# A change to a kernel

A Trainium2 kernel in raw Bass. Each change is traced through the code before it is run; then its result is given, and at the end why.

## The inputs

From the reference program:

~~~python
D_MODEL = 1024
BATCH = 1
SEQ = 512
DEPTH = 1
D_MIX = D_MODEL
ATTN_WIDTH = D_MIX // 2
HEAD_DIM = 64
N_HEADS = ATTN_WIDTH // HEAD_DIM
CONV_WIDTH = D_MIX - ATTN_WIDTH
CONV_GROUPS = CONV_WIDTH // HEAD_DIM
CONV_K = 31
D_IN = 3 * ATTN_WIDTH + N_HEADS + 2 * CONV_WIDTH
D_FF = int(math.ceil((8 * D_MODEL / 3) / 256) * 256)
Q_BLOCK = 128
N_MOD = 6
EPS = 1e-6
DEPTH_2 = 2
N_A_LAYERS = DEPTH_2 // 2
N_B_LAYERS = DEPTH_2 - N_A_LAYERS
M_EXPAND = 2
M_D_INNER = M_EXPAND * D_MODEL
M_HEADDIM = 64
M_HEADS = M_D_INNER // M_HEADDIM
M_GROUPS = 4
M_D_STATE = 128
M_D_CONV = 4
M_CHUNK = 128
M_CONV_DIM = M_D_INNER + 2 * M_GROUPS * M_D_STATE
M_IN_DIM = 2 * M_D_INNER + 2 * M_GROUPS * M_D_STATE + M_HEADS
SB_HEAD_DIM = 64
SB_HEADS = D_MODEL // SB_HEAD_DIM
SB_WIDTH = SB_HEADS * SB_HEAD_DIM
SB_BLOCK = 128
_drawn_inputs = setup_inputs
def setup_inputs(seed=0):
    out = dict(first_inputs(seed))
    for name, value in second_inputs(seed + 1).items():
        if name != "x":
            out[name + "_2"] = value
    return out
def setup_inputs(seed=0):
    import zlib
    import numpy as np
    out = dict(_drawn_inputs(seed))
    spreads = {}
    factors = {'conv_b': 8.0,
     'conv_ln_g': 3.706,
     'conv_ln_b': 8.0,
     'mix_pre_g': 2.847,
     'mix_post_g': 3.576,
     'ffn_pre_g': 2.721,
     'ffn_post_g': 4.053,
     'ada_b': 3.491,
     'ada_b_2': 4.789,
     'norm_g_2': 2.669,
     'm_conv_b_2': 8.0,
     'm_d_2': 11.914,
     'm_norm_g_2': 4.145,
     'kv_ada_b_2': 8.0,
     'kv_norm_g_2': 8.0}
    for name, (base, spread) in spreads.items():
        noise = np.random.default_rng([zlib.crc32(name.encode()), seed]).standard_normal(out[name].shape)
        drawn = base * np.exp(spread * noise) if base else spread * noise
        out[name] = __import__('jax').numpy.asarray(drawn.astype(out[name].dtype))
    for name, factor in factors.items():
        out[name] = (out[name] * factor).astype(out[name].dtype)
    return out
~~~

## The kernel

This version passes the check below. Parts that the changes do not touch are left out, as marked.

~~~python
from contextlib import ExitStack
import numpy as np
import concourse.bass as bass
from concourse import mybir
F32 = mybir.dt.float32
F32R = mybir.dt.float32r
ALU = mybir.AluOpType
ACT = mybir.ActivationFunctionType
AX = mybir.AxisListType
P = 128
S = 512
TB = S // P
D = 1024
KT = D // P
# ... lines 15 to 34 left out
FIRST = {}
# ... lines 36 to 56 left out
def at(c, i):
    return c + 2 * i
# ... lines 59 to 69 left out
def build(nc, x_in, panels, ada, vecs, cst, w_f, w_dt, x_kept, ac_rows, out):
    ctx = ExitStack()
    with ctx:
        def sem(name):
            return ctx.enter_context(nc.semaphore(name))
# ... lines 75 to 85 left out
        wlo = sbuf(ctx, "wlo", [P, 2, 16, P], F32R)
# ... lines 87 to 96 left out
        ps = ctx.enter_context(nc.psum_tensor("ps", [P, 8, S], F32))
# ... lines 98 to 109 left out
        hi_split = sem("hi_split")
        lo_split = sem("lo_split")
        panels_used = sem("panels_used")
        pair_free = [sem("pair_free0"), sem("pair_free1")]
# ... lines 114 to 128 left out
        def load_panel(e, c, i):
            if c + (0 if isinstance(i, int) else 0) >= 2 or not isinstance(i, int):
                e.wait_ge(lo_split, at(c - 1, i))
            e.dma_start(raw[:, c % 2, :, :].rearrange("p t n -> p (t n)"),
                        panels[at(c, i)]).then_inc(w_landed[c % 2], 16)
        def load_ada(e, c, i):
            if c >= ADA_POOL + 2 or not isinstance(i, int):
                e.wait_ge(acc_ready, at(c - 1, i))
            e.dma_start(ada_raw[:, c % 2, :, :].rearrange("p k n -> p (k n)"),
                        ada[at(c, i)]).then_inc(ada_landed[c % 2], 16)
        def split_hi(e, c, i):
            e.wait_ge(w_landed[c % 2], (c // 2 + i + 1) * 16)
            if c >= 2 or not isinstance(i, int):
                e.wait_ge(panels_used, at(c - 1, i))
            e.activation(whi[:, c % 2, :, :], raw[:, c % 2, :, :], ACT.Copy).then_inc(hi_split, 1)
        def split_lo(e, c, i):
            e.wait_ge(hi_split, at(c + 1, i))
            e.tensor_tensor(wlo[:, c % 2, :, :], raw[:, c % 2, :, :], whi[:, c % 2, :, :].bitcast(F32),
                            ALU.subtract).then_inc(lo_split, 1)
        def ada_reduce(e, c, i, sums=None):
# ... lines 149 to 153 left out
            for width, before, done in ((4, ada_mul, ada_add), (2, ada_add, ada_add2), (1, ada_add2, acc_ready)):
                e.wait_ge(before, at(c + 1 - ADA_POOL, i))
                if width == 1 and sums is None:
                    e.wait_ge(mod_done, at(c - 1, i))
                part = ada_raw[:, c % 2, 0:width, :]
                e.tensor_tensor((ada_acc[:, c % 2, :] if sums is None else sums).unsqueeze(1) if width == 1 else part, part,
                                ada_raw[:, c % 2, width:2 * width, :], ALU.add).then_inc(done, 1)
        def ada_columns(e, c, i):
            e.wait_ge(acc_ready, at(c + 1, i))
# ... lines 163 to 167 left out
        def ada_rows(pe, n, c, src, bank, col=0, apart=2):
# ... lines 169 to 171 left out
            for half in range(2):
                for g in range(TB):
                    k = 2 * g + half
                    mm = pe.matmul(ps[32 * g:32 * g + 32, bank, col:col + 256], cs[:, which, k:k + 1].to_broadcast([P, 32]),
                                   src[:, k, :], start=half == 0, stop=half == 1, skip_group_check=True)
            mm.then_inc(rows_done, 1)
        def ada_keep(act, n, bank, col=0):
# ... lines 179 to 182 left out
        def ada_turn(pe, n, c, bank=MODB):
# ... lines 184 to 186 left out
                               start=True, stop=True)
            mm.then_inc(mod_done, 1)
        def read_mod(e, a0, a1, bank=MODB):
            e.wait_ge(mod_done, a1)
            lo, hi = 2 * a0, 2 * a1
# ... lines 192 to 210 stand in the diff
            def step(i, u):
                if load:
                    load_panel(e, c0 + u + 4, i)
                if hi:
                    split_hi(e, c0 + u + 2, i)
                if lo:
                    split_lo(e, c0 + u + 2, i)
# ... lines 218 to 224 left out
        nsem = {k: sem(k) for k in ("bank_done", "kept", "sq_ready", "ss_used", "std_ready", "rs_ready", "spread", "scaled",
                                    "x_new0", "x_new1", "ss_late", "y_scaled", "r_kept", "out_pool", "h0_ready", "hi_ready", "lo_ready", "coef_ready", "out_ready",
                                    "out_stored")}
        done = {k: 0 for k in nsem}
        warm = sbuf(ctx, "warm", [P, 8])
        rsq = sbuf(ctx, "rsq", [P, P])
        ORDER = [7, 6, 0, 1, 2, 3, 4, 5]
        SUMS_AFTER = {3: (0, 1, 2), 5: (3, 4), 7: (5, 6)}
        SPARE = {1: 0, 3: 1, 5: 3, 7: 5}
        def counting(**used):
            base = dict(done)
            for name, n in used.items():
                done[name] += n
            return lambda name, count: (nsem[name], base[name] + count)
        def token_sums(pe, no, s, j, sq, bank):
            pe.wait_ge(*no("sq_ready", s * KT + j + 1))
            for b in range(TB):
                mm = pe.matmul(ps[32 * b:32 * b + 32, bank, 0:P], ones[:, 0:32],
                               sq[:, (s * KT + j) % sq.shape[1], b * P:(b + 1) * P], start=j == 0, stop=j == KT - 1,
                               skip_group_check=True)
            mm.then_inc(nsem["ss_used"], 1)
        HALF = (slice(0, S // 2), slice(S // 2, S))
        ROWS = (slice(0, P // 2), slice(P // 2, P))
        def half_sums(pe, a, bank, src, first, final):
            for i in range(2):
                b = 2 * a + i
                mm = pe.matmul(ps[32 * b:32 * b + 32, bank, 0:P], ones[:, 0:32], src[:, i * P:(i + 1) * P], start=first,
                               stop=final, skip_group_check=True)
            return mm
        def half_std(act, a, bank):
            act.activation(rsq[ROWS[a], :], ps[ROWS[a], bank, 0:P], ACT.Sqrt, bias=eps[ROWS[a], 0:1],
                           scale=1.0 / D).then_inc(nsem["std_ready"], 1)
        def half_rs(dve, no, a):
            dve.wait_ge(*no("std_ready", a + 1))
            dve.reciprocal(rsq[ROWS[a], :], rsq[ROWS[a], :]).then_inc(nsem["rs_ready"], 1)
        def half_spread(pe, no, a, bank):
# ... lines 261 to 264 left out
            mm.then_inc(nsem["spread"], 1)
        def token_std(act, no, s, bank):
            act.wait_ge(*no("ss_used", (s + 1) * KT))
            act.activation(rsq[:], ps[:, bank, 0:P], ACT.Sqrt, bias=eps[:, 0:1],
                           scale=1.0 / D).then_inc(nsem["std_ready"], 1)
        def token_rs(dve, no, s):
            dve.wait_ge(*no("std_ready", s + 1))
            dve.reciprocal(rsq[:], rsq[:]).then_inc(nsem["rs_ready"], 1)
        def spread(pe, no, s, bank):
# ... lines 274 to 277 left out
            mm.then_inc(nsem["spread"], 1)
        def post_norm(post, gate, y, sq, last, late):
            N = nsem
            no = counting(bank_done=KT - 1, kept=KT, sq_ready=2 * KT, ss_used=2 * KT, std_ready=2, rs_ready=2, spread=2,
                          scaled=KT, x_new0=KT // 2, x_new1=KT // 2, coef_ready=1)
# ... lines 283 to 287 left out
            def on_pe(pe, part):
                for j, b in enumerate(ORDER):
                    part(b).then_inc(N["bank_done"] if j < KT - 1 else panels_used, 1)
# ... lines 291 to 336 left out
            def on_dve(dve):
# ... lines 338 to 344 left out
                dve.wait_ge(*no("spread", 1))
                for j, k in enumerate(ORDER):
                    part = ps[:, SPARE[j], :] if j % 2 else y[:, k, :]
                    dve.tensor_tensor(part, y[:, k, :], ps[:, ORDER[0], :], ALU.mult).then_inc(N["scaled"], 1)
                    if j % 2:
                        dve.wait_ge(*no("scaled", j + 1))
                        dve.tensor_tensor(x[:, k, :], x[:, k, :], part, ALU.add).then_inc(N["x_new1"], 1)
                split_lo(dve, last + 2, 0)
                token_rs(dve, no, 1)
                dve.wait_ge(*no("spread", 2))
                for r in range(2):
                    dve.wait_ge(*no(f"x_new{r}", KT // 2))
            def on_pool(pool):
                for j in range(0, KT, 2):
                    k = ORDER[j]
                    pool.wait_ge(*no("scaled", j + 1))
                    pool.tensor_tensor(x[:, k, :], x[:, k, :], y[:, k, :], ALU.add).then_inc(N["x_new0"], 1)
            return dict(pe=on_pe, act=on_act, coefs=coefs, mods=mods, dve=on_dve, pool=on_pool)
        def norm_coefs(dve, gain, sc, slot, k0=0, k1=KT):
            dve.scalar_tensor_tensor(out=coef[:, slot, k0:k1], in0=m(sc)[:, k0:k1], scalar=1.0, in1=gain[:, k0:k1],
                                     op0=ALU.add, op1=ALU.mult).then_inc(nsem["coef_ready"], 1)
        def pre_norm(gain, sc, sh, thi, tlo, h0, rs, slot=1, parts=1):
            N = nsem
# ... lines 368 to 392 left out
            def on_pe(pe, c, qc, k0=0, k1=KT):
                if k0 == 0:
                    pe.wait_ge(pair_free[qc % 2], qc // 2 + 1)
                    pe.wait_ge(lo_split, c + 1)
                for k in range(k0, k1):
                    for part, weights in ((0, (whi, wlo)), (1, (whi,))):
                        pe.wait_ge(*no("lo_ready" if part else "hi_ready", k + 1))
# ... lines 400 to 457 left out
        with ExitStack() as seg:
# ... lines 459 to 467 left out
            with nc.Block() as block:
# ... lines 469 to 484 left out
                def _(act):
# ... lines 486 to 490 left out
                    for k in range(KT):
                        act.activation(xsq[:, k, :], x[:, k, :], ACT.Square).then_inc(nsem["sq_ready"], 1)
                    act.wait_ge(pair_free[0], 1)
# ... lines 494 to 510 left out
                def _(dve):
                    dve.memset(eps[:], EPS).then_inc(pair_free[0], 1)
                    dve.memset(coef[:], 0.0).then_inc(pair_free[1], 1)
# ... lines 514 to 518 left out
                    for i in range(TB):
# ... lines 520 to 525 left out
                        if i == 0:
                            dve.wait_ge(*x0("spread", 1))
# ... lines 528 to 568 left out
        with ExitStack() as kept:
            with ExitStack() as seg:
# ... lines 571 to 618 left out
                def conv_taps(dve, n0, n1):
                    for n in range(n0, min(n1, len(TAPS))):
                        j, tap = TAPS[n]
                        w = v("conv_w", j * CK + tap)
                        src = u[:, j, tap:tap + S]
# ... lines 624 to 633 left out
                with nc.Block() as block:
                    @block.sync
                    def _(sp):
# ... lines 637 to 639 left out
                        for kind, j in ((one[0], int(one[1:])) for one in order):
# ... lines 641 to 643 left out
                            else:
                                sp.wait_ge(lo_split, j - 1)
# ... lines 646 to 656 left out
                    def _(pe):
# ... lines 658 to 666 left out
                        def logits(n):
# ... lines 668 to 670 left out
                            if n == 0:
                                pe.wait_ge(pair_free[0], 4)
                                pe.wait_ge(pair_free[1], 4)
# ... lines 674 to 702 left out
                        def values(n):
                            t, qb = units[n]
                            pe.wait_ge(A["pt"], n + 1)
                            if n == 0:
                                pe.wait_ge(pair_free[0], 5)
# ... lines 708 to 719 left out
                        def project(m):
                            H, r = divmod(m, KT)
                            name, c, b = HALVES[H]
                            if r == 0:
                                if b == 0:
                                    pe.wait_ge(lo_split, c + 1)
                                if H >= 2:
                                    pe.wait_ge(A["hfree"], H - 1)
                                else:
                                    pe.wait_ge(pair_free[0], 5)
# ... lines 730 to 745 left out
                        def out_part(r, b, k2):
                            src = (qhi, qlo) if r < 2 else (hhi, hlo)
# ... lines 748 to 1065 left out
        with ExitStack() as kept:
# ... lines 1067 to 1072 left out
            with ExitStack() as seg:
# ... lines 1074 to 1086 left out
                with nc.Block() as block:
# ... lines 1088 to 1146 left out
                    def _(pe):
# ... lines 1148 to 1155 left out
                        def product(c, i, kt, b, k2):
                            for j, (w, part) in enumerate(PASSES):
                                src = (fhi, flo)[part]
                                mm = pe.matmul(ps[:, b, :], w[:, c % 2, k2 * 8 + b, :],
                                               src[:, kt, :] if isinstance(i, int) else src[:, bass.ds(kt + i * 4, 1), :],
                                               start=kt == 0 and j == 0, stop=kt == FT - 1 and j == 2,
                                               skip_group_check=True)
# ... lines 1163 to 1179 left out
        with ExitStack() as seg:
# ... lines 1181 to 1196 left out
            c0, q0, cm = FIRST["z"], 44, FIRST["m_out"]
# ... lines 1198 to 1238 left out
            with ExitStack() as tmp:
# ... lines 1240 to 1279 left out
                with nc.Block() as block:
# ... lines 1281 to 1306 left out
                    def _(pe):
# ... lines 1308 to 1333 left out
                        def squares(g):
                            if g >= 2:
                                pe.wait_ge(G["scaled"], 4 * (g - 1))
                            for t in range(4 * g, 4 * g + 4):
                                pe.wait_ge(G["sq"], t + 1)
                                for b in range(TB):
                                    mm = pe.matmul(ps[32 * b:32 * b + 32, 4 + g % 2, 0:P], ones[:, 0:32],
                                                   gsq[:, t % 4, b * P:(b + 1) * P], start=t % 4 == 0, stop=t % 4 == 3,
                                                   skip_group_check=True)
                                mm.then_inc(G["ss"], 1)
                        def group_spread(g):
# ... lines 1345 to 1349 left out
                            mm.then_inc(G["spread"], 1)
# ... lines 1351 to 1427 left out
                        def m_panel(k):
                            half, g = divmod(k, MG)
                            cp = cm + k
                            pe.wait_ge(lo_split, cp + 1)
                            if k == MG:
                                pe.wait_ge(G["scaled"], MT)
# ... lines 1434 to 1457 left out
                        for k in range(2 * MG - 1):
                            m_panel(k)
                            for t in {4: (0, 1), 5: (2, 3)}.get(k, ()):
                                pe.wait_ge(*no("x_new1", 4))
                                pe.wait_ge(*no("sq_ready", t + 1))
                                for a in range(2):
                                    half_sums(pe, a, 2 + a, xsq[:, t % 2, HALF[a]], t == 0,
                                              False).then_inc(nsem["ss_late" if a else "ss_used"], 1)
                        def late_sums(a, i):
                            n = i if a == 0 or i == 0 else 3 + i
                            pe.wait_ge(*no("sq_ready", 5 + n))
                            half_sums(pe, a, 2 + a, LATE_SQ[0][:, HALF[a]] if i == 0 else LATE_SQ[n], False,
                                      i == 3).then_inc(nsem["ss_late" if a else "ss_used"], 1)
                        k = 2 * MG - 1
                        pe.wait_ge(lo_split, cm + k + 1)
                        for n, (a, t) in enumerate(LATE):
                            if a == 1:
                                pe.wait_ge(*no("x_new1", 2 + n))
                            for j in range(4):
                                mm = m_part(k, j, t - 4, slice(0, S) if a is None else HALF[a])
                            mm.then_inc(nsem["bank_done"] if n < 6 else panels_used, 1)
# ... lines 1479 to 1486 left out
                        pe.wait_ge(pair_free[kq % 2], kq // 2 + 1)
                        pe.wait_ge(lo_split, kp + 1)
# ... lines 1489 to 1504 left out
                    def _(act):
                        act.activation(aneg[:, 0:1], v("a_log"), ACT.Exp).then_inc(dt_seq, 1)
                        def conv_step(i, r):
                            pair = (qx + r) % 2
                            act.wait_ge(panels_used, at(cx + r + 1, i))
# ... lines 1510 to 1530 left out
                        def take_z(p):
# ... lines 1532 to 1536 left out
                            act.activation(dst, ps[:, 2 * pair:2 * pair + 2, :],
                                           ACT.Copy).then_inc(pair_free[pair], 1)
                        def silu_z(p):
                            dst = x[:, 2 * p:2 * p + 2, :] if p < 4 else zb[:, 2 * p - 8:2 * p - 6, :]
                            act.wait_ge(pair_free[(q0 + p) % 2], (q0 + p) // 2 + 2)
# ... lines 1542 to 1548 left out
                        def x_square(act, t):
                            act.wait_ge(*no("x_new1", t + 1))
# ... lines 1551 to 1553 left out
                            act.activation(xsq[:, t % 2, :], x[:, t, :], ACT.Square).then_inc(nsem["sq_ready"], 1)
                        def late_square(n):
                            a, t = LATE[n]
                            cols = slice(0, S) if a is None else HALF[a]
                            act.wait_ge(*no("x_new1", 5 + n))
                            act.activation(LATE_SQ[n], x[:, t, cols], ACT.Square).then_inc(nsem["sq_ready"], 1)
                        def kv_high(a, k):
                            n = a * KT + k
                            act.wait_ge(*no("h0_ready", n + 1))
                            act.activation(hhi[:, k, HALF[a]], kv_h0(n), ACT.Identity,
                                           bias=m("kvsh")[:, k:k + 1]).then_inc(nsem["hi_ready"], 1)
# ... lines 1565 to 1656 left out
                    def _(dve):
# ... lines 1658 to 1660 left out
                        def conv_step(i, r):
# ... lines 1662 to 1676 left out
                            dve.sem_inc(pair_free[pair], 1)
# ... lines 1678 to 1718 left out
                        for c in range(TB):
# ... lines 1720 to 1748 left out
                            for g in range(MG):
# ... lines 1750 to 1772 left out
                                if c == TB - 1:
# ... lines 1774 to 1782 left out
                                    if g == MG - 1:
                                        for n in range(NN - 3, NN):
                                            for p in taken_at(n):
                                                split_lo(dve, c0 + p + 2, 0)
# ... lines 1787 to 1800 left out
                        split_lo(dve, cm + 2, 0)
                        norm_lo(dve, 2)
                        group_rs(dve, 3)
                        split_lo(dve, cm + 3, 0)
# ... lines 1805 to 1808 left out
                        def x_step(t):
                            dve.wait_ge(panels_used, cm + MG)
                            dve.scalar_tensor_tensor(out=x[:, t, :], in0=ps[:, t, :], scalar=m("mg")[:, t:t + 1],
                                                     in1=x[:, t, :], op0=ALU.mult,
                                                     op1=ALU.add).then_inc(nsem["x_new1"], 1)
                        def late_step(n):
                            a, t = LATE[n]
                            cols = slice(0, S) if a is None else HALF[a]
                            if n < 6:
                                dve.wait_ge(*no("bank_done", n + 1))
                            else:
                                dve.wait_ge(panels_used, cm + 2 * MG)
                            dve.scalar_tensor_tensor(out=x[:, t, cols], in0=ps[:, t, cols], scalar=m("mg")[:, t:t + 1],
                                                     in1=x[:, t, cols], op0=ALU.mult,
                                                     op1=ALU.add).then_inc(nsem["x_new1"], 1)
                        def kv_low(a, k):
                            n = a * KT + k
                            dve.wait_ge(*no("hi_ready", n + 1))
                            dve.scalar_tensor_tensor(out=hlo[:, k, HALF[a]], in0=kv_h0(n), scalar=m("kvsh")[:, k:k + 1],
                                                     in1=hhi[:, k, HALF[a]].bitcast(F32), op0=ALU.add,
                                                     op1=ALU.subtract).then_inc(nsem["lo_ready"], 1)
                        def kv_norm(a, k):
# ... lines 1831 to 1833 left out
                            dve.scalar_tensor_tensor(out=kv_h0(n), in0=x[:, k, HALF[a]], scalar=coef[:, 1, k:k + 1],
                                                     in1=ps[:, 7 - a, HALF[a]], op0=ALU.mult,
                                                     op1=ALU.mult).then_inc(nsem["h0_ready"], 1)
                            if k >= 1:
                                kv_low(a, k - 1)
                        for k in range(2, MT // 2 - 1):
                            split_lo(dve, cm + k + 2, 0)
# ... lines 1841 to 1845 left out
                        half_rs(dve, no, 0)
                        late_step(5)
                        dve.wait_ge(*no("coef_ready", 1))
                        dve.wait_ge(*no("x_new1", 8))
                        dve.wait_ge(*no("spread", 1))
                        for k in range(KT):
# ... lines 1852 to 1854 left out
                            if k == 5:
                                half_rs(dve, no, 1)
                        kv_low(0, KT - 1)
                        dve.wait_ge(*no("x_new1", 11))
                        dve.wait_ge(*no("spread", 2))
# ... lines 1860 to 1866 stand in the diff
            v2 = sbuf(seg, "v2", [P, TB, D])
            QS = 3
            qhi = sbuf(seg, "qhi", [P, QS, S], F32R)
            qlo = sbuf(seg, "qlo", [P, QS, S], F32R)
            h2hi = sbuf(seg, "h2hi", [P, KT, S], F32R)
# ... lines 1872 to 1877 left out
            og = x[:, 6:8, :]
            amt = ada_raw[:, 0, :, :].rearrange("p k n -> p (k n)").rearrange("p (a h s) -> p a h s", a=2, h=2)
            z2 = ada_raw[:, 1, :, :].rearrange("p k n -> p (k n)").rearrange("p (a s) -> p a s", a=4)
            rest = sbuf(seg, "rest", [P, 2, 2, S + 1])
            h0 = rest[:, 0, :, 0:S]
# ... lines 1883 to 1892 stand in the diff
            fsq = v2[:].rearrange("p a (b s) -> p (a b) s", b=2)
            B = {k: sem("b_" + k) for k in ("own", "z_done", "sig", "keep", "rest", "am", "t_done", "amt",
                                            "pv_done", "og", "ohi", "olo", "half", "khi", "qhi", "qfree", "zsig",
                                            "zfree")}
            sb0 = FIRST["sb_out"]
# ... lines 1898 to 1907 left out
            with nc.Block() as block:
                @block.sync
                def _(sp):
# ... lines 1911 to 1913 left out
                    for j in range(4, 6):
                        sp.wait_ge(lo_split, c0 + j - 1)
                        sp.dma_start(raw[:, (c0 + j) % 2, :, :].rearrange("p t n -> p (t n)"),
                                     panels[place(j)]).then_inc(w_landed[(c0 + j) % 2], 16)
                    sp.dma_start(x_kept, x[:]).then_inc(x_stored, 16)
                    for j in range(6, 20):
                        sp.wait_ge(lo_split, c0 + j - 1)
                        sp.dma_start(raw[:, (c0 + j) % 2, :, :].rearrange("p t n -> p (t n)"),
                                     panels[place(j)]).then_inc(w_landed[(c0 + j) % 2], 16)
# ... lines 1923 to 1935 stand in the diff
                    for r in range(2):
                        ada_reduce(pool, NADA - 2 + r, 0)
                    for n in range(NU):
                        nk = (n % TB + 1) * P
                        pool.wait_ge(B["rest"], n + 1)
                        pool.tensor_tensor(sig[:, n % 3, :, 0:nk], sig[:, n % 3, :, 0:nk],
                                           rest[:, n % 2, :, S - nk + 1:S + 1], ALU.mult).then_inc(B["am"], 1)
                    for a in range(2):
                        pool.wait_ge(*fin("r_kept", a + 1))
                        for i, j in enumerate(BY_POOL):
                            k = ORDER[j]
                            pool.wait_ge(*fin("y_scaled", 3 * a + i + 1))
                            pool.tensor_tensor(y[:, k, HALF[a]], y[:, k, HALF[a]], r_kept[:, a, :],
                                               ALU.mult).then_inc(nsem["out_pool"], 1)
                @block.tensor
                def _(pe):
# ... lines 1952 to 1958 left out
                    def logits(n):
# ... lines 1960 to 1962 left out
                        if n == 0:
                            pe.wait_ge(pair_free[1], (q0 + 7) // 2 + 2)
# ... lines 1965 to 1968 left out
                        for u, (q, k) in enumerate(((qhi, khi), (qhi, klo), (qlo, khi))):
                            for e in range(2):
                                r0 = HD * e
                                mm = pe.matmul(ps[:, 2 + e, 0:nw], q[r0:r0 + HD, t % QS, qb * P:nk],
                                               k[r0:r0 + HD, t, 0:nw], start=u == 0, stop=u == 2, skip_group_check=True)
# ... lines 1974 to 1983 left out
                    def values(n):
# ... lines 1985 to 1990 left out
                        for kb in range(qb + 1):
                            for e in range(2):
                                h, r0 = 2 * t + e, HD * e
                                mm = pe.matmul(ps[r0:r0 + HD, 4 if t % 2 else 7, qb * P:(qb + 1) * P],
                                               v2[:, kb, h * HD:(h + 1) * HD],
                                               amt[:, n % 2, e, kb * P:(kb + 1) * P],
                                               start=kb == 0, stop=kb == qb, skip_group_check=True)
                        mm.then_inc(B["pv_done"], 1)
                    def project(n, kt):
                        mh, r = divmod(n, STEPS)
                        name, i, b, c = half_of(mh)
                        if r == 0 and kt == 0:
                            if b == 0:
                                pe.wait_ge(lo_split, c + 1)
                            if mh == 0:
                                pe.wait_ge(pair_free[0], (q0 + 8) // 2 + 2)
# ... lines 2007 to 2013 left out
                        for u, (w, part) in enumerate(PASSES):
                            mm = pe.matmul(ps[:, b, :], w[:, c % 2, 2 * k + b, :], (h2hi, h2lo)[part][:, k, :],
# ... lines 2016 to 2020 left out
                    def out_part(r, b, k2i, cols=slice(0, S)):
                        for u, (w, part) in enumerate(PASSES):
                            mm = pe.matmul(ps[:, b, cols], w[:, (sb0 + r) % 2, k2i * 8 + b, :],
                                           (hhi, hlo)[part][:, 2 * r + k2i, cols],
                                           start=(r == 0 and k2i == 0 and u == 0),
                                           stop=(r == KT // 2 - 1 and k2i == 1 and u == 2),
                                           skip_group_check=True)
# ... lines 2028 to 2031 left out
                    for n in range(NU + 3):
# ... lines 2033 to 2037 left out
                        elif n < HALVES * STEPS + 2:
                            b = n - HALVES * STEPS
                            if b == 0:
                                pe.wait_ge(lo_split, sb0 + 1)
# ... lines 2042 to 2044 left out
                        elif n < NU:
                            if n == HALVES * STEPS + 2:
                                pe.wait_ge(lo_split, sb0 + 2)
# ... lines 2048 to 2074 left out
                    pe.wait_ge(lo_split, sb0 + 3)
                    pe.wait_ge(B["olo"], 6)
                    for k2i in range(2):
                        for b in range(8):
                            mm = out_part(2, b, k2i)
                    mm.then_inc(panels_used, 1)
                    pe.wait_ge(lo_split, sb0 + 4)
                    pe.wait_ge(B["olo"], 8)
                    def final_sums(a, j):
                        pe.wait_ge(*fin("sq_ready", read_at(a, j)))
                        half_sums(pe, a, ORDER[a], fsq[:, j, HALF[a]], j == 0,
                                  j == KT - 1).then_inc(nsem["ss_late" if a else "ss_used"], 1)
                    for j in range(2):
                        for k2i in range(2):
                            mm = out_part(3, ORDER[j], k2i)
                        mm.then_inc(nsem["bank_done"], 1)
                    for j in range(2, KT):
                        for k2i in range(2):
                            mm = out_part(3, ORDER[j], k2i, HALF[0])
                        mm.then_inc(nsem["bank_done"], 1)
# ... lines 2095 to 2100 stand in the diff
                            mm = out_part(3, ORDER[j], k2i, HALF[1])
                        mm.then_inc(nsem["bank_done"] if j < KT - 1 else panels_used, 1)
                        if j == 2:
                            for t in range(4, KT):
                                final_sums(0, t)
# ... lines 2106 to 2112 stand in the diff
                    half_spread(pe, fin, 1, ORDER[1])
                @block.scalar
                def _(act):
                    for j in range(9):
                        pair = (q0 + j) % 2
                        act.wait_ge(panels_used, c0 + j + 1)
                        bank = ps[:, 2 * pair:2 * pair + 2, :]
                        if j in (4, 5, 6, 8):
                            r = min(j - 4, 3)
                            act.activation(v2[:, :, r * 256:(r + 1) * 256],
                                           bank.rearrange("p a (b c) -> p (a b) c", b=2),
                                           ACT.Copy).then_inc(pair_free[pair], 1)
# ... lines 2125 to 2181 left out
                    def square(a, j, cols):
                        act.wait_ge(*fin("x_new1", read_at(a, j)))
                        act.activation(fsq[:, j, cols], x[:, ORDER[j], cols], ACT.Square).then_inc(nsem["sq_ready"], 1)
                    def gain(a, j):
                        k = ORDER[j]
                        act.activation(y[:, k, HALF[a]], x[:, k, HALF[a]], ACT.Copy,
                                       scale=v("final", k)).then_inc(nsem["y_scaled"], 1)
                    def keep_rs(a):
                        act.wait_ge(*fin("spread", a + 1))
                        act.activation(r_kept[:, a, :], ps[:, ORDER[a], HALF[a]], ACT.Copy).then_inc(nsem["r_kept"], 1)
                    for j in range(2):
                        square(0, j, slice(0, S))
                    for j in range(2, KT):
                        square(0, j, HALF[0])
                    act.wait_ge(*fin("ss_used", KT))
                    half_std(act, 0, ORDER[0])
                    for j in range(2, KT - 1):
# ... lines 2199 to 2206 stand in the diff
                        gain(1, j)
# ... lines 2208 to 2213 stand in the diff
                    for j in range(9):
                        pair = (q0 + j) % 2
                        bank = ps[:, 2 * pair:2 * pair + 2, :]
                        if j < 4:
                            dve.wait_ge(B["khi"], j + 1)
                            dve.tensor_tensor(klo[:, 2 * j:2 * j + 2, :], bank,
                                              khi[:, 2 * j:2 * j + 2, :].bitcast(F32),
                                              ALU.subtract).then_inc(pair_free[pair], 1)
                        elif j == 7:
                            dve.wait_ge(B["qhi"], 1)
                            dve.scalar_tensor_tensor(out=qlo[:, 0:2, :], in0=bank, scalar=scale,
                                                     in1=qhi[:, 0:2, :].bitcast(F32), op0=ALU.mult,
                                                     op1=ALU.subtract).then_inc(pair_free[pair], 1)
                        if j < 8:
                            split_lo(dve, c0 + j + 2, 0)
# ... lines 2229 to 2233 left out
                    def turn_half(mh):
# ... lines 2235 to 2246 left out
                        if b == 1:
                            split_lo(dve, c + 2, 0)
# ... lines 2249 to 2259 left out
                    for n in range(NU + 6):
# ... lines 2261 to 2268 left out
                        if n == 0:
                            split_lo(dve, c0 + 10, 0)
# ... lines 2271 to 2276 left out
                    for r in range(2, 4):
                        split_lo(dve, sb0 + r, 0)
                    dve.wait_ge(x_back, 32)
                    def x_step(a, j, cols):
                        k = ORDER[j]
                        if read_at(a, j) < 14:
                            dve.wait_ge(*fin("bank_done", read_at(a, j)))
                        else:
                            dve.wait_ge(panels_used, sb0 + 4)
                        dve.scalar_tensor_tensor(out=x[:, k, cols], in0=ps[:, k, cols], scalar=m("sg")[:, k:k + 1],
                                                 in1=x[:, k, cols], op0=ALU.mult, op1=ALU.add).then_inc(nsem["x_new1"], 1)
                    def scaled(a, j):
                        k = ORDER[j]
                        dve.scalar_tensor_tensor(out=y[:, k, HALF[a]], in0=x[:, k, HALF[a]], scalar=v("final", k),
                                                 in1=ps[:, ORDER[a], HALF[a]], op0=ALU.mult,
                                                 op1=ALU.mult).then_inc(nsem["out_ready"], 1)
                    for j in range(2):
                        x_step(0, j, slice(0, S))
                    for j in range(2, KT):
                        x_step(0, j, HALF[0])
                    for j in range(2, KT):
# ... lines 2298 to 2311 stand in the diff
                        scaled(1, j)
def _tiles(a):
    return a.reshape(-1, P).T
def _in_panel(w):
    return w.reshape(KT, P, 2, P).transpose(1, 0, 2, 3).reshape(P, 2048)
def _in_panels(w):
# ... lines 2318 to 2330 left out
def kernel(**inputs):
# ... lines 2332 to 2354 left out
    vectors = dict(
# ... lines 2356 to 2387 left out
~~~

## The check

Each version is built for the chip and then run in the instruction-level simulator with its race detector on. The run must end, and the outputs must be finite and agree with the reference within bounds. A version can fail by a data race, a semaphore race, a deadlock, NaN or inf, wrong values, a read of memory that it has not written, or a refusal by the build. The simulator fills memory that was never written with NaN and refuses most reads of bytes that still belong to an earlier tile. The race detector takes semaphore waits and drains, with what follows from them, as order. Queue order serves between TensorE's matmuls and transposes, except in the row-tile case below; on another engine it does not order a compute instruction's write after an earlier compute instruction's read, whatever the distance. It also counts as data races, when nothing orders them, two engines on one PSUM bank and 32-partition quadrant, reads included; two matmuls from different row tiles of one tiling mode into one bank and quadrant; and two Pool instructions in which different Q7 cores both read or both write the same 16 partitions, the cores being counted from each operand's start partition. A wait on an engine's compute instruction covers its earlier compute instructions. Most reads of SBUF or PSUM bytes last written under another tensor's name are refused, padding included.

## Change 1, to the kernel above

~~~diff
--- before.py
+++ after.py
@@ -192,19 +192,28 @@
             e.tensor_tensor(mod[:, lo:hi], ps[:, bank, lo:hi], v("ada_b")[:, lo:hi], ALU.add).then_inc(mod_read, 1)
         PASSES = ((whi, 0), (whi, 1), (wlo, 0))
         def in_panel(e, c, qc, i, src, by_token):
-            e.wait_ge(lo_split, at(c + 1, i))
-            e.wait_ge(pair_free[qc % 2], qc // 2 + 1 + i)
-            for b in range(TB if by_token else 2):
-                for k in range(KT):
-                    for n, (w, part) in enumerate(PASSES):
-                        flags = dict(start=(k == 0 and n == 0), stop=(k == KT - 1 and n == 2))
-                        if by_token:
+            if by_token:
+                e.wait_ge(lo_split, at(c + 1, i))
+                e.wait_ge(pair_free[qc % 2], qc // 2 + 1 + i)
+                for b in range(TB):
+                    for k in range(KT):
+                        for n, (w, part) in enumerate(PASSES):
                             o = ps[:, 2 * (qc % 2) + b // 2, (b % 2) * 256:(b % 2) * 256 + 256]
-                            mm = e.matmul(o, src[part][:, k, b * P:(b + 1) * P],
-                                          w[:, c % 2, 2 * k:2 * k + 2, :], **flags)
-                        else:
-                            mm = e.matmul(ps[:, 2 * (qc % 2) + b, :], w[:, c % 2, 2 * k + b, :],
-                                          src[part][:, k, :], **flags)
+                            mm = e.matmul(o, src[part][:, k, b * P:(b + 1) * P], w[:, c % 2, 2 * k:2 * k + 2, :],
+                                          start=(k == 0 and n == 0), stop=(k == KT - 1 and n == 2))
+            else:
+                e.wait_ge(hi_split, at(c + 1, i))
+                e.wait_ge(pair_free[qc % 2], qc // 2 + 1 + i)
+                for b in range(2):
+                    for k in range(KT):
+                        for n, (w, part) in enumerate(PASSES[:2]):
+                            e.matmul(ps[:, 2 * (qc % 2) + b, :], w[:, c % 2, 2 * k + b, :], src[part][:, k, :],
+                                     start=(k == 0 and n == 0), stop=False, skip_group_check=True)
+                e.wait_ge(lo_split, at(c + 1, i))
+                for b in range(2):
+                    for k in range(KT):
+                        mm = e.matmul(ps[:, 2 * (qc % 2) + b, :], wlo[:, c % 2, 2 * k + b, :], src[0][:, k, :],
+                                      start=False, stop=k == KT - 1, skip_group_check=True)
             mm.then_inc(panels_used, 1)
         def stream(e, name, *, load=False, hi=False, lo=False, keep_last=0):
             c0, n = FIRST[name], COUNT[name]
@@ -1860,7 +1869,6 @@
                         for k in range(KT):
                             kv_norm(1, k)
                         kv_low(1, KT - 1)
-                        split_lo(dve, cm + 9, 0)
         with ExitStack() as seg:
             y, khi, klo = shared_sbuf(seg, ("y", [P, KT, S], F32),
                                       [("khi", [P, KT, S], F32R), ("klo", [P, KT, S], F32R)])
@@ -1883,10 +1891,9 @@
             pre4 = pre_norm(v("norm2", KT, KT), "ssc", "ssh", h2hi, h2lo, h0,
                             ((HALF[0], ps[:, 7, HALF[0]]), (HALF[1], ps[:, 6, HALF[1]])), slot=2)
             fin = counting(bank_done=13, x_new1=14, sq_ready=14, ss_used=KT, ss_late=KT, std_ready=2, rs_ready=2, spread=2,
-                           y_scaled=6, r_kept=2, out_ready=10, out_pool=6, out_stored=16 * 2 * KT)
+                           y_scaled=6, r_kept=2, out_ready=10, out_pool=6, out_stored=16 * KT)
             BY_POOL = (2, 4, 6)
             BY_DVE = (0, 1, 3, 5, 7)
-            STORES = [(a, j) for a in range(2) for j in (0, 2, 1, 4, 3, 6, 5, 7)]
             r_kept = rest[:, 0, :, 0:S // 2]
             def read_at(a, j):
                 return j + 1 if j < 2 or a == 0 else j + 7
@@ -1923,13 +1930,15 @@
                     sp.wait_ge(B["t_done"], NU)
                     sp.wait_ge(B["olo"], KT)
                     sp.dma_start(x[:], x_kept).then_inc(x_back, 16)
-                    for a, j in STORES:
-                        if j in BY_POOL:
-                            sp.wait_ge(*fin("out_pool", 3 * a + BY_POOL.index(j) + 1))
-                        else:
-                            sp.wait_ge(*fin("out_ready", 5 * a + BY_DVE.index(j) + 1))
-                        sp.dma_start(out[ORDER[j]][:, HALF[a]], y[:, ORDER[j], HALF[a]]).then_inc(nsem["out_stored"], 16)
-                    sp.wait_ge(*fin("out_stored", 16 * 2 * KT))
+                    for a in range(2):
+                        for j in range(0, KT, 2):
+                            if j in BY_POOL:
+                                sp.wait_ge(*fin("out_pool", 3 * a + BY_POOL.index(j) + 1))
+                            sp.wait_ge(*fin("out_ready", 5 * a + BY_DVE.index(j + 1) + 1))
+                            k = min(ORDER[j], ORDER[j + 1])
+                            sp.dma_start(out[k:k + 2].rearrange("k p s -> p k s")[:, :, HALF[a]],
+                                         y[:, k:k + 2, HALF[a]]).then_inc(nsem["out_stored"], 16)
+                    sp.wait_ge(*fin("out_stored", 16 * KT))
                 @block.gpsimd
                 def _(pool):
                     pre4["all_low"](pool)
@@ -2095,6 +2104,8 @@
                         if j == 5:
                             for t in range(4):
                                 final_sums(0, t)
+                                if t < 2:
+                                    final_sums(1, t)
                     for j in range(2, KT):
                         pe.wait_ge(*fin("x_new1", j + 1))
                         for k2i in range(2):
@@ -2106,7 +2117,7 @@
                         if j == 5:
                             half_spread(pe, fin, 0, ORDER[0])
                         if j == 6:
-                            for t in range(6):
+                            for t in range(2, 6):
                                 final_sums(1, t)
                     for t in (6, 7):
                         final_sums(1, t)
@@ -2199,8 +2210,9 @@
                         square(1, j, HALF[1])
                         if j - 2 < len(BY_POOL):
                             gain(0, BY_POOL[j - 2])
+                        if j == 5:
+                            keep_rs(0)
                     square(1, KT - 1, HALF[1])
-                    keep_rs(0)
                     act.wait_ge(*fin("ss_late", KT))
                     half_std(act, 1, ORDER[1])
                     for j in BY_POOL:
@@ -2208,6 +2220,7 @@
                     keep_rs(1)
                 @block.vector
                 def _(dve):
+                    split_lo(dve, c0 + 1, 0)
                     dve.memset(own[:, 0:S - P], 0.0).then_inc(B["own"], 1)
                     dve.tensor_copy(own[:, S - P:S], ident).then_inc(B["own"], 1)
                     dve.memset(rest[:, :, :, S:S + 1], 0.0).then_inc(B["own"], 1)
@@ -2298,14 +2311,16 @@
                         x_step(1, j, HALF[1])
                         if j == 3:
                             half_rs(dve, fin, 0)
+                        if j == 6:
+                            dve.wait_ge(*fin("x_new1", KT))
+                            dve.wait_ge(*fin("spread", 1))
+                            dve.wait_ge(*fin("r_kept", 1))
+                            for t in BY_DVE[:3]:
+                                scaled(0, t)
+                    for t in BY_DVE[3:]:
+                        scaled(0, t)
+                    half_rs(dve, fin, 1)
                     dve.wait_ge(*fin("x_new1", 14))
-                    dve.wait_ge(*fin("spread", 1))
-                    dve.wait_ge(*fin("r_kept", 1))
-                    for j in BY_DVE[:2]:
-                        scaled(0, j)
-                    half_rs(dve, fin, 1)
-                    for j in BY_DVE[2:]:
-                        scaled(0, j)
                     dve.wait_ge(*fin("spread", 2))
                     dve.wait_ge(*fin("r_kept", 2))
                     for j in BY_DVE:
~~~

### Trace

1. The diff, hunk by hunk.
 - `in_panel`: the non-token branch waits on `hi_split`, runs the two `whi` passes over both banks, then waits on `lo_split` and runs the `wlo` pass (whi, wlo, banks 2*(qc%2)+b).
 - `split_lo(dve, cm + 9, 0)` leaves the end of one block.
 - `out_stored` becomes 16*KT and `STORES` goes.
 - The sp stores become eight paired DMAs.
 - PE: `final_sums(1, t)` for t = 0, 1 moves into the first-half loop at j == 5.
 - PE: the later group at j == 6 becomes t = 2..5.
 - ACT: `keep_rs(0)` moves to after `square(1, 5)`.
 - DVE: `split_lo(dve, c0 + 1, 0)` opens the last block.
 - DVE: `scaled(0, ...)` and `half_rs(fin, 1)` are reordered.

2. `in_panel`: can the whi passes read unwritten weights? `split_hi` increments `hi_split` after writing whi slot c%2, and `hi_split >= at(c + 1, i)` covers panel c. The next write of that slot, `split_hi` of c+2, waits `panels_used` at c+1, which comes from the final `wlo` matmul. `split_lo` only reads whi, so it does not conflict. For the wlo slot, `split_lo` of c+2 follows `hi_split` of c+2, which follows the same `panels_used`.

3. Accumulation: bank b gets start=True at k == 0, n == 0 and start=False afterwards. The two open groups, b = 0 and 1, are in different banks. The Trainium skill's PSUM page limits the clearing by a first matmul to its own 2 KiB bank, so b = 1's start leaves b = 0's bits set. The third pass adds with start=False, and `mm` is assigned before `then_inc`. The sum has the same 24 terms per bank in another order.

4. The moved split: `for k in range(2, MT // 2 - 1)` with MT = 16 runs cm+4..cm+8, so `lo_split` reaches cm+9 in the old block. The printed PE wait there is `kp + 1`; if kp is cm+8 that is cm+9, which is met. In the new block the first DVE line brings the count to cm+10, and sp's j = 4 wait is c0+3, met after `split_lo(c0 + 2)`. Whether an sp load of c0+3 stands in the old block is in left-out lines, so this place stays unsettled and is not counted as a fault.

5. Stores: ORDER is 7,6,0,1,2,3,4,5, so the pairs give k = 6, 0, 2, 4, each two adjacent tiles. For a = 0, j = 0, the wait is `out_ready` 0 + index(1) + 1 = 2, covering j = 0 and 1. For j = 2 the waits are `out_pool` 1 and `out_ready` 3. For j = 6, a = 1, they are `out_pool` 6 and `out_ready` 10. Eight DMAs give 128 = 16*8. The SBUF side keeps partitions in dim 0. These counts agree.

6. PE sums moved early. `final_sums(1, t)` waits `sq_ready` at `read_at(1, t)`, which is t + 1 for t < 2. It calls `half_sums(pe, 1, ORDER[1], ...)`: ORDER[1] = 6, b = 2 and 3, so it writes ps[64:96, 6, 0:128] and ps[96:128, 6, 0:128] with start=True at t == 0. Who else holds bank 6 then? `out_part(3, ORDER[1], k2i)` completed tile 6 of the output there, and DVE reads it in `x_step(0, 1, slice(0, S))`: `in0=ps[:, 6, :]`, all partitions, all 512 columns, incrementing `x_new1` to 2.

7. What orders that read before the write at t = 0? In the first-half loop the issue order on PE at j == 5 is final_sums(0, 0), final_sums(1, 0), final_sums(0, 1), final_sums(1, 1). The first two wait on `sq_ready` 1. ACT's first increment is `square(0, 0, ...)`, which waits `x_new1` 1, the signal of `x_step(0, 0)`, a read of bank 7. So PE knows that bank 7 has been read, and nothing about `x_step(0, 1)`.

8. Does an earlier PE wait close it? The two groups before, `for j in range(2)` and `for j in range(2, KT)` with HALF[0], contain only `out_part` and increments of `bank_done`. The waits before them are `lo_split` sb0+4 and `olo` 8, both older than the final x steps. The `pe.wait_ge(*fin("x_new1", j + 1))` lines start only in the second-half loop, after this point. In the old code `final_sums(1, 0)` stood at j == 6 of that loop, behind `x_new1` 7, which includes the read of bank 6; the move leaves that wait behind.

9. Could the fin bases hide it? `counting` gives each semaphore its own base, and square and x_step increment one each, so `sq_ready` base+1 needs only `x_new1` base+1. `x_step(0, 1)` itself waits `bank_done` 2 and can still be reading when `sq_ready` 1 arrives. Only at final_sums(0, 1), with `sq_ready` 2, does PE learn of it, which is one call too late. The write also shares bank 6, quadrants 2 and 3 with the DVE read; the skill's PSUM page says such an overlap by two engines is a collision on the chip.

10. The rest of the tail. PE's half_spread(0) at j == 5 needs DVE's half_rs(0) at j == 3, which needs half_std(0), issued before ACT's later loop. `keep_rs(0)` follows square(1, 5), which needs x_step(1, 5), itself before DVE's wait at j == 6. DVE waits `spread` 1 and `r_kept` 1 there, both reachable. PE needs nothing from `scaled`. No cycle forms, and `scaled` reads bank 7 only after ACT's read is done.

11. Forecast: the forward-moved `final_sums(1, 0)` writes bank 6 with no order after `x_step(0, 1)`'s read of it. The missing edge exists on every schedule, so the race detector should report it. The deadlock left open in step 4 rests on unseen lines and ranks below it. The remaining changes close.

Verdict before the run: it fails with a data race (chance of passing: 4 in 100).

### Result

The version failed with a data race.

~~~text
PsumBankConflict: PSUM bank conflict (core 0): PE WRITE(ps) and the earlier DVE READ(ps) both use PSUM bank 6, partitions 64-95, and nothing orders them: the earlier instruction is DVE instruction #979 and engine PE is only synchronized with DVE instructions through #978.
Prior Instruction I-11184 : DVE TensorScalarPtr wait:S[bank_done]>=22 out=[dt.float32@x_set+3072:[[4096, 128], [1, 512]]] in=[dt.float32@ps_set+3072:[[4096, 128], [1, 512]], dt.float32@mod_set+110:[[112, 128], [1, 1]], dt.float32@x_set+3072:[[4096, 128], [1, 512]]] op0=AluOpType.mult reverse0=False op1=AluOpType.add reverse1=False apply_transpose=False is_tensor_scalar_addr=False is_scalar_tensor_tensor=True is_tensor_tensor_scan=False negate_second_output=False  update:S[x_new1]++1
Current Instruction I-10376 :  PE Matmult wait:S[sq_ready]>=52 out=[dt.float32@ps_set+265216:[[4096, 32], [1, 128]]] in=[dt.float32@v2_set+256:[[4096, 128], [1, 128]], dt.float32@consts_set+512:[[640, 128], [1, 32]]] start_tensor_calc=True stop_tensor_calc=False tile_size=(128, 32) tile_position=(0, 64) 
~~~

## Trying a fix

Steps 6 to 9 found this: DVE #979, waiting `bank_done` 22, is `x_step(0, 1)` on bank 6; `sq_ready` 52 covers only #978. Repair: issue `final_sums(1, 0)` after `final_sums(0, 1)`, whose `sq_ready` count implies that read, needing no new wait.

~~~diff
--- before.py
+++ after.py
@@ -2105,6 +2105,6 @@
                             for t in range(4):
                                 final_sums(0, t)
-                                if t < 2:
-                                    final_sums(1, t)
+                                if 0 < t < 3:
+                                    final_sums(1, t - 1)
                     for j in range(2, KT):
                         pe.wait_ge(*fin("x_new1", j + 1))
~~~

The wait in `final_sums(0, 1)` needs `square(0, 1)`, which waits for `x_step(0, 1)`, so the first write to bank 6 now follows the DVE read. Still one call each for t = 0 and 1, in order, so `ss_late` still reaches KT. The later squares, spreads, paired stores and `out_ready` counts trace cleanly; the remaining risk is a fault in the unexecuted tail or in left-out lines. Chance of passing: 90 in 100.

The patched version passed the check.

The pass confirms the cure: `final_sums(1, 0)` writes bank 6 only after `x_step(0, 1)` has read the output that `out_part` left there. It was not run on a chip. `final_sums(1, 0)` now also follows `square(0, 1)`, slightly more than the read alone needs, and `final_sums(1, 1)` follows `final_sums(0, 2)`. Both calls stay in the first-half loop, so the early start is kept bar one place each. No run tested the other hunks alone.

## Why change 1 failed

The deciding rule comes from the check's text: two engines on one PSUM bank and quadrant need an order, reads included. Before the change PE had that order twice by then: from the `sq_ready` wait of `final_sums(0, 1)` in the first-half loop, and again from the `x_new1` waits of its second-half loop. The change put `final_sums(1, 0)` ahead of both. The Trainium skill's PSUM page says such an overlap raises `PSUM_COLLISION` and can return wrong reads. The matmul may also overwrite columns 0 to 127 before they are read. A chip is exposed to harm; how often the timing meets it was not run.

The trace in hindsight. The forecast was right, by the real cause; steps 6 to 9 decided it. Step 4 rested on left-out lines and left a possible deadlock around the moved `split_lo`. The failing run had already reached the tail's `final_sums`, and the patched version keeps that move and passes, so the doubt is settled for the simulator.

To carry over. When a matmul into a reused PSUM bank is moved earlier, check that the waits before it, directly or through other waits, still order it after every earlier access by another engine to the quadrants of that bank that it writes, reads included. A wait on its input may prove only that a neighbouring bank was read, as `sq_ready` 1 did here for bank 7 and not bank 6.
